# A change to a kernel

A Trainium2 kernel in raw Bass. Each change is traced through the code before it is run; then its result is given, and at the end why.

## The inputs

From the reference program:

~~~python
D_MODEL = 1024
BATCH = 1
SEQ = 512
DEPTH = 2
GRID_W = 64
CTX_LEN = 256
N_EVEN = (DEPTH + 1) // 2
N_ODD = DEPTH // 2
NORM_EPS = 1e-6
N_MOD = 6
SSD_WIDTH = D_MODEL
SSD_HEAD_DIM = 64
SSD_HEADS = SSD_WIDTH // SSD_HEAD_DIM
SSD_STATE = 128
SSD_GROUPS = 2
SSD_CONV = 3
SSD_CHUNK = 128
SSD_XBC = SSD_WIDTH + 2 * SSD_GROUPS * SSD_STATE
DT_PROJ_SCALE = 0.1
HY_WIDTH = D_MODEL
HY_SHORT = 3
HY_BANDS = 16
HY_EMB = 1 + 2 * HY_BANDS
HY_FFN = 64
HY_FAST_DECAY = 0.3
HY_SLOW_DECAY = 1.5
HY_DECAY_TARGET = 1e-2
COL_XBC = SSD_WIDTH
COL_DT = COL_XBC + SSD_XBC
COL_HY = COL_DT + 2 * SSD_HEADS
IN_COLS = COL_HY + 3 * HY_WIDTH
MIX_WIDTH = SSD_WIDTH + HY_WIDTH
ATTN_HEAD_DIM = 64
ATTN_Q_HEADS = 16
ATTN_KV_HEADS = 4
ATTN_GROUP = ATTN_Q_HEADS // ATTN_KV_HEADS
ATTN_Q_WIDTH = ATTN_Q_HEADS * ATTN_HEAD_DIM
ATTN_KV_WIDTH = ATTN_KV_HEADS * ATTN_HEAD_DIM
QKV_COLS = ATTN_Q_WIDTH + 2 * ATTN_KV_WIDTH
ATTN_SCALE = ATTN_HEAD_DIM ** -0.5
WINDOW = 128
ATTN_BLOCK = 128
~~~

The reference program's inputs, by name, type and shape:

~~~text
x: float32 [1, 512, 1024]
c: float32 [1, 1024]
ctx: float32 [1, 256, 1024]
c_ctx: float32 [1024]
ada_w: float32 [2, 1024, 6144]
ada_b: float32 [2, 6144]
norm1_g: float32 [2, 1024]
norm2_g: float32 [2, 1024]
hy_in_w: float32 [1, 1024, 5664]
ssd_conv_w: float32 [1, 3, 1536]
ssd_conv_b: float32 [1, 1536]
ssd_dt_bias: float32 [1, 2, 16]
ssd_a_log: float32 [1, 2, 16]
ssd_d: float32 [1, 16]
ssd_norm_g: float32 [1, 1024]
hy_conv_w: float32 [1, 3, 3072]
hy_conv_b: float32 [1, 3072]
hy_w1: float32 [1, 33, 64]
hy_b1: float32 [1, 64]
hy_w2: float32 [1, 64, 64]
hy_b2: float32 [1, 64]
hy_w3: float32 [1, 64, 64]
hy_b3: float32 [1, 64]
hy_w4: float32 [1, 64, 2048]
hy_freq: float32 [1, 3, 64]
hy_bias: float32 [1, 1024]
hy_out_w: float32 [1, 2048, 1024]
attn_qkv_w: float32 [1, 1024, 1536]
attn_sinks: float32 [1, 16]
attn_out_w: float32 [1, 1024, 1024]
ffn_w_in: float32 [2, 1024, 5632]
ffn_w_out: float32 [2, 2816, 1024]
final_g: float32 [1024]
~~~

## The kernel

This version passes the check below. Parts that the changes do not touch are left out, as marked.

~~~python
import concourse.bass as bass
import numpy as np
from concourse import mybir
from contextlib import ExitStack
D = 1024
LAT, CTX = 512, 256
TOK = LAT + CTX
P = 128
KT = D // P
HEADS, HD, GROUPS, STATE = 16, 64, 2, 128
XBC_BLKS = (D + 2 * GROUPS * STATE) // P
HY_FFN, HY_BANDS = 64, 16
# ... lines 13 to 15 left out
FB = FFN // P
FH = FB // 2
KV, QH = 4, 16
EPS = 1e-6
# ... lines 20 to 26 stand in the diff
HALF = JT // 2
DOWN = (6, 5)
SEGS = ((0, LAT), (LAT, TOK))
_cols = {}
_at = 0
for _n, _w in (("ada_b", 2 * 48), ("n1", 16), ("n2", 16), ("fin", 8), ("sng", 8), ("scw", 3 * 12), ("scb", 12),
               ("hcw", 3 * 24), ("hcb", 24), ("dskip", 8), ("cc", 16), ("sink", 16), ("dtb", 32), ("alog", 32),
               ("eps", 2)):
# ... lines 35 to 41 stand in the diff
        at[name] = len(jobs)
        jobs.extend(items)
    ada0 = [("ada", 0, n) for n in range(24)]
    ada1 = [("ada", 1, n) for n in range(24)]
# ... lines 46 to 55 left out
        for half in range(2):
# ... lines 57 to 59 left out
JOBS, AT = weight_jobs()
# ... lines 61 to 64 left out
    for kind, layer, _ in JOBS:
# ... lines 66 to 79 left out
PAIR = {g: n for n, g in enumerate([g for g, job in enumerate(JOBS) if job[0] == "ada"][::2])}
# ... lines 81 to 93 left out
class Count:
    def __init__(self, eng, sem):
        self.eng, self.sem, self.n, self.i, self.per = eng, sem, 0, None, 0
# ... lines 97 to 102 left out
    def link(self, ins):
        self.eng.wait_ge(self.sem, self.inc(ins))
    def enter(self, i, per):
        self.i, self.per, self.base = i, per, self.n
        if not isinstance(i, int):
            self.first = True
    def leave(self, times):
        assert self.n - self.base == self.per, (self.n - self.base, self.per)
        self.n = self.base + self.per * times
        self.i = None
def build_kernel(nc, A, out):
# ... lines 114 to 117 left out
    AX = mybir.AxisListType
    ctx = ExitStack()
    with ctx:
        def sb(name, shape):
            return ctx.enter_context(nc.sbuf_tensor(name, shape, f32))
        def sem(name):
            return ctx.enter_context(nc.semaphore(name))
        x_at = -(-nc.sbuf_base // 32) * 32
        Xt = sb("residual", [P, KT * TOK])
        X = Xt[:, :].rearrange("p (k t) -> p k t", k=KT)
        hn_at = -(-nc.sbuf_base // 32) * 32
# ... lines 129 to 135 stand in the diff
        MARK = sb("mark", [P, 2])
        GA = sb("gains", [P, 4, KT, 2])
        CS = sb("silu_c", [P, KT, 2])
        Tt = sb("temps", [P, 4 * TOK])
        r_at = -(-nc.sbuf_base // 32) * 32
        R = sb("phase", [P, 29184])
# ... lines 142 to 145 left out
        def part(name, base, at, *dims):
# ... lines 147 to 163 left out
        OTH = part("attended_hi", hn_at, 0, KT, LAT)
        OTL = part("attended_lo", r_at, 16896, KT, LAT)
        HN = HNt[:, :].rearrange("p (k t) -> p k t", k=KT)
        T = Tt[:, :].rearrange("p (k t) -> p k t", k=4)
        def region(at, *dims):
            n = 1
            for d in dims:
                n *= d
            names = "abcd"[:len(dims)]
            ap = R[:, at:at + n]
            if len(dims) == 1:
                return ap
            return ap.rearrange(f"p ({' '.join(names)}) -> p {' '.join(names)}",
                                **{names[i]: dims[i] for i in range(1, len(dims))})
        def inside(base, at, *dims):
            n = 1
            for d in dims:
                n *= d
            names = "abcd"[:len(dims)]
            ap = base[:, at:at + n]
            if len(dims) == 1:
                return ap
            return ap.rearrange(f"p ({' '.join(names)}) -> p {' '.join(names)}",
                                **{names[i]: dims[i] for i in range(1, len(dims))})
        KS = region(0, 2, 6, D)
        UT = region(12288, 6, KT, P)
        G = region(12288, KT, TOK)
# ... lines 191 to 203 left out
        FBV = inside(Xt, 2496, 9)
        ZT = inside(Xt, 2560, TOK)
        Z = region(0, KT, TOK)
        XBC = region(18432, XBC_BLKS, TOK)
        XT_ = region(6144, 6, KT, P)
        BT = region(27648, 6, 2, P)
        QT = region(0, KT, LAT)
# ... lines 211 to 223 stand in the diff
        XDE = inside(HNt, 4096, 1024)
        BST = [inside(HNt, 5120, 4, P), spare[:, 1024:1536].rearrange("p (a b) -> p a b", a=4)]
        CBM = inside(HNt, 5632, 2, 2, P)
        HST = inside(Tt, 0, 2, 1024)
        DTS = inside(Tt, 2048, 1024)
# ... lines 229 to 233 left out
        PS = ctx.enter_context(nc.psum_tensor("psum", [P, 8, 512], f32))
        PSF = PS[:, :, :].rearrange("p b c -> p (b c)")
# ... lines 236 to 242 left out
        def vec(name, n, w=1):
            return V[:, _cols[name] + n:_cols[name] + n + w]
        def dvec(name, base, i, step=1):
            at = i * step + (_cols[name] + base)
# ... lines 247 to 252 left out
        x_in, c_in, v_in, small_in, t3_in, t4_in, win_in, rope_in = (
            sem(n) for n in ("x_in", "c_in", "v_in", "small_in", "t3_in", "t4_in", "win_in", "rope_in"))
        silu_c, mods_a, mods_b = sem("silu_c_ready"), sem("mods_a_ready"), sem("mods_b_ready")
        gains_ready = sem("gains_ready")
        names = """filter_bias filter_mm filter_arg filter_reduced filter_sin
            kg_mm kg_free kg_sd kg_sq kg_ssq kg_root kg_order kd_mm kd_ev bias_in
            sq_ready sq_mm norm_sqrt norm_mul hn_ready conv_first
            u_ready tp_mm tp_copied u_mm u_prod p_ready inv_mm g_ready
            x_stored xt_mm xt_copied dt_mm dt_abs dt_exp dt_ready dec_mm dec_ready dx_ready states_zero
# ... lines 262 to 269 stand in the diff
         sq_ready, sq_mm, n_sqrt, n_mul, hn_ready, cv_act,
         u_ready, tp_mm, tp_copied, u_mm, u_prod, p_ready, inv_mm, g_ready,
         xs_ready, xt_mm, xt_copied, dt_mm, dta_raw, sp_exp, dt_a, dec_mm, dec_ready, dx_ready, st_zero,
# ... lines 273 to 280 stand in the diff
        def read(gs, i, b, eng):
            eng.wait_ge(pair_free[PLAN[gs[0]][b][0]], along([PLAN[g][b][1] + 1 for g in gs], i))
        def loops(eng, n, body, chain=None, per=0):
            if n == 0:
# ... lines 285 to 288 left out
            if chain is None:
                with eng.Fori(0, n) as i:
                    body(i)
                return
            with eng.Fori(0, n) as i:
# ... lines 294 to 299 stand in the diff
                body([first + r], 0, r)
            full = (count - peel) // SLOTS
            def turn(i):
                for r in range(SLOTS):
                    body([first + peel + n * SLOTS + r for n in range(full)], i, i * SLOTS + (peel + r))
            loops(eng, full, turn, chain, per)
# ... lines 306 to 314 left out
        def _(sp):
# ... lines 316 to 326 left out
            def run(first, end, old):
                full = (end - first) // SLOTS
                def turn(i):
                    for r in range(SLOTS):
                        load([first + n * SLOTS + r for n in range(full)], i, old)
                loops(sp, full, turn)
                for g in range(first + full * SLOTS, end):
                    load([g], 0, old)
            cuts = {0, SLOTS, G0 + 1, G0 + SLOTS, len(JOBS)}
# ... lines 336 to 338 left out
            cuts = sorted(cuts)
            for lo, hi in zip(cuts, cuts[1:]):
                run(lo, hi, "" if lo < SLOTS else "steps" if lo == G0 + 1 else "product")
            for half in range(2):
                ks = slice(half * KT // 2, (half + 1) * KT // 2)
                sp.wait_ge(fin_ready, (half + 1) * KT // 2)
                sp.dma_start(out[:, ks, :], HN[:, ks, 0:LAT]).then_inc(out_done, 16)
            sp.wait_ge(out_done, 32)
        @block.tensor
        def _(pe):
            mm = pe.matmul
# ... lines 350 to 434 left out
            rows = []
# ... lines 436 to 456 left out
            for c in range(2):
# ... lines 458 to 482 left out
                for f in range(6):
                    lat = f < 4
                    ts = range(4) if lat else range(4, 6)
                    L = LAT if lat else CTX
# ... lines 487 to 674 left out
            first = pair(pair_ready([G0], 0, 0))
            tiles([G0], first, 0, KT, mixed, SEGS, True, False, mixed_waits)
# ... lines 677 to 703 left out
            def rotated(b, n):
                read([AT["qkv"] + n // 2], 0, b, pe)
                if n:
                    pe.wait_ge(q_done, n)
                mm(PS[:, 6, :], C[:, ROT, :], T[:, b, 0:LAT], start=True, stop=True).then_inc(q_rot, 1)
# ... lines 709 to 714 left out
            for t in range(6):
                acc = PSF[:, 2048 + 256 * t:2048 + 256 * t + 256] if t < 4 else PS[:, 7, 256 * (t - 4):256 * (t - 3)]
                for k in range(KT):
# ... lines 718 to 721 left out
                    prev = mm(acc, h, wl, start=False, stop=False)
                    ins = mm(acc, l, wh, start=False, stop=k == KT - 1)
            prev.then_inc(blocks_done, 1)
            ins.then_inc(blocks_done, 1)
            for b in range(2):
                rotated(b, 8 + b)
            pe.wait_ge(k_done, 2)
# ... lines 729 to 796 stand in the diff
            feed_forward(1, 3, LS)
            norm_sum(4, LS)
        @block.scalar
        def _(act):
            ch = Count(act, a_ch)
            run = act.activation
            Id = ACT.Identity
            def apart():
                act.wait_ge(v_in, 16)
            act.dma_start(V[:, 0:VEC_W - 2], A["vec"]).then_inc(v_in, 16)
            act.dma_start(ZT[0:HY_EMB, :], A["zfeat"]).then_inc(small_in, 16)
            act.dma_start(W1S[0:HY_EMB, :], A["hy_w1"]).then_inc(small_in, 16)
            act.dma_start(WS[0:64, 0, :], A["hy_w2"]).then_inc(small_in, 16)
# ... lines 810 to 816 stand in the diff
            act.dma_start(WD[:, :, :], A["w_dt"]).then_inc(wdt_in, 16)
            act.wait_ge(v_in, 16)
            act.wait_ge(eps_ready, 1)
            run(CS[:, :, :], V[:, _cols["cc"]:_cols["cc"] + 16].rearrange("p (k c) -> p k c", c=2),
                ACT.Silu).then_inc(silu_c, 1)
            def copy_row(gs, i):
                act.wait_ge(blocks_done, along([2 * g + 4 for g in gs], i))
                first = len(gs) == 1 and PAIR[gs[0]] == 0
                if not first:
                    act.wait_ge(flipped, along([PAIR[g] for g in gs], i))
                run(ROWS[PAIR[gs[-1]] >= 8][0:2, :], PS[0:2, 6, :], ACT.Copy).then_inc(row_copied, 1)
            copy_row([AT["ada_a"]], 0)
            for layer in range(3):
                act.wait_ge(mlp_mm, layer + 1)
                act.wait_ge(fb_ready, 1)
                run(HF[0:64, layer, :], PSF[0:64, 0:TOK], Id, scale=FBV[0:64, layer:layer + 1],
                    bias=FBV[0:64, 6 + layer:7 + layer]).then_inc(mlp_arg, 1)
# ... lines 834 to 837 left out
            for c in range(2):
# ... lines 839 to 847 left out
                if c:
                    act.wait_ge(kg_mm, 12)
                    act.dma_start(X[:, :, :], A["xT"]).then_inc(x_in, 16)
                act.wait_ge(kg_ssq, c + 1)
                run(KR[0], PS[:, 4, 0:16], ACT.Sqrt, scale=0.5, bias=vec("eps", 0)).then_inc(kg_root, 1)
# ... lines 853 to 855 left out
                run(INV[:, :, :], PS[:, 4:6, :], ACT.Copy).then_inc(inv_ready, 1)
# ... lines 857 to 861 left out
            def root(segs=SEGS):
                n = 2 * segs[-1][1] // P
                run(RS[0][:, 0:n], NS[:, 0:n], ACT.Sqrt, scale=1.0 / D, bias=vec("eps", 0)).then_inc(n_sqrt, 1)
            def high_parts(muls, segs=SEGS, high=HNH):
                lo, hi = segs[0][0], segs[-1][1]
                for k in range(KT):
                    act.wait_ge(n_mul, muls + k + 1)
                    run(high[:, k, lo:hi], HN[:, k, lo:hi], ACT.Copy).then_inc(hn_hi, 1)
# ... lines 870 to 872 left out
            def conv_first(gs, i, b, wname, bname, blk, tbuf, wait=None):
# ... lines 874 to 878 left out
                run(T[:, tbuf, :], pair(u), Id, scale=blk(wname), bias=blk(bname)).then_inc(cv_act, 1)
            act.wait_ge(kd_mm, 24)
            act.dma_start(C4[:, :, :], A["tab4"].rearrange("p (a b) -> p a b", a=2)).then_inc(t4_in, 16)
# ... lines 882 to 943 left out
            for n in range(6):
# ... lines 945 to 963 left out
                if n == 3:
                    act.wait_ge(dec_mm, 1)
                    run(DEC, PS[:, 6, 0:384], ACT.Exp).then_inc(dec_ready, 1)
            act.wait_ge(blocks_done, 2 * G0)
            act.dma_start(X[:, :, :], A["xT"]).then_inc(x_in, 16)
            def place_b(s, d, t):
# ... lines 970 to 973 left out
                run(BST[d][:, 2:4, :], BT[:, bass.ds(t, 1), :, :].rearrange("p a b c -> p (a b) c"),
                    ACT.Copy).then_inc(s_bst, 1)
            def turn(s0, chunks, last):
                for d in range(2):
                    s = s0 + d
                    for b in range(4):
# ... lines 980 to 985 left out
                        run(LEB[:, r, :], PSF[:, 1024 * r:1024 * r + 1024], ACT.Exp).then_inc(s_exp, 1)
# ... lines 987 to 991 left out
            for k in range(KT):
                run(YGH[:, 1, k, :], G[:, k, :], ACT.Copy).then_inc(mix_hi, 1)
            for k in range(KT):
# ... lines 995 to 997 left out
                run(T[:, k % 2, :], XBC[:, k, :], ACT.Square).then_inc(sq_ready, 1)
            act.wait_ge(sq_mm, KT)
            run(T[:, 2, :], NP, ACT.Sqrt, scale=1.0 / D, bias=vec("eps", 0)).then_inc(n_sqrt, 1)
            for k in range(KT):
                act.wait_ge(n_mul, KT + k + 1)
                run(YGH[:, 0, k, :], XBC[:, k, :], ACT.Copy).then_inc(mix_hi, 1)
            def feed_forward(layer, n, segs):
# ... lines 1005 to 1008 left out
                lo, hi = segs[0][0], segs[-1][1]
                for half in range(2):
                    name = f"up{layer}{half}"
                    done = FH * (2 * layer + half)
                    def up(gs, i, r):
                        act.wait_ge(blocks_done, along([2 * g + 1 for g in gs], i))
                        act.wait_ge(pair_free[1], along([PLAN[g][1][1] for g in gs], i))
                        run(T[:, 0, lo:hi], pair(0)[:, lo:hi], ACT.Silu).then_inc(pair_free[0], 1)
                        read(gs, i, 1, act)
                        apart()
                        run(at_row(HIDH, r)[:, lo:hi], T[:, 1, lo:hi], ACT.Copy).then_inc(hid_hi, 1)
# ... lines 1020 to 1025 left out
            for n in range(5):
                g = AT["qkv"] + n
                w = LAT if n < 4 else TOK
                for b in range(2):
                    m = 2 * n + b
                    act.wait_ge(blocks_done, 2 * g + 1 + b)
                    if m >= 2:
                        act.wait_ge(q_done, m - 1)
                    run(T[:, b, 0:w], pair(b)[:, 0:w], ACT.Copy).then_inc(pair_free[b], 1)
            g = AT["qkv"] + 5
            act.wait_ge(blocks_done, 2 * g + 2)
# ... lines 1037 to 1082 stand in the diff
            root((SEGS[0],))
        @block.vector
        def _(dve):
            ch = Count(dve, v_ch)
            TS, TT, STT = dve.tensor_scalar, dve.tensor_tensor, dve.scalar_tensor_tensor
# ... lines 1088 to 1094 left out
            for layer in range(3):
# ... lines 1096 to 1101 left out
                TS(h, h, PI_IN, -PI_IN, ALU.min, ALU.max).then_inc(mlp_red, 1)
# ... lines 1103 to 1113 left out
            for c in range(2):
                for t in range(6):
                    n = 6 * c + t
                    if t == 0:
                        dve.wait_ge(win2_in if c else win_in, 16)
# ... lines 1119 to 1128 left out
                    TT(SD[:, 1, t, :], hf, hb, ALU.subtract).then_inc(kg_sd, 1)
                    dve.wait_ge(kg_sd, n + 1)
                dve.wait_ge(kg_root, c + 1)
                dve.wait_ge(bias2_in if c else bias_in, 16)
                dve.reciprocal(KR[1], KR[0]).then_inc(kg_rec, 1)
# ... lines 1134 to 1145 left out
            def norm(n, which=None, layer=0, shift=0, segs=SEGS, last=False):
                lo, hi = segs[0][0], segs[-1][1]
                dve.wait_ge(n_sqrt, n + 1)
                c = 2 * hi // P
                dve.reciprocal(RS[1][:, 0:c], RS[0][:, 0:c]).then_inc(n_rec, 1)
# ... lines 1151 to 1268 left out
            def at(ap3, t):
# ... lines 1270 to 1348 left out
            def res(name, layer, m, segs, squares=True):
                two = name == "out1"
                lo, hi = segs[0][0], segs[-1][1]
# ... lines 1352 to 1381 left out
            def feed_forward(layer, n, segs):
                norm(n + 1, 2 * layer + 1, layer, 3, segs)
                lo, hi = segs[0][0], segs[-1][1]
                for half in range(2):
                    name = f"{layer}{half}"
                    done = FH * (2 * layer + half)
                    def up(gs, i, r):
# ... lines 1389 to 1391 left out
                        TT(T[:, 1, lo:hi], T[:, 0, lo:hi], pair(1)[:, lo:hi], ALU.mult).then_inc(pair_free[1], 1)
                        dve.wait_ge(hid_hi, r + (done + 1))
                        TT(at_row(HIDL, r)[:, lo:hi], T[:, 1, lo:hi], at_row(HIDH, r)[:, lo:hi].bitcast(f32),
                           ALU.subtract).then_inc(hid_ready, 1)
# ... lines 1396 to 1404 left out
            for m in range(10):
# ... lines 1406 to 1413 left out
                TT(T[:, 2, 0:LAT], PS[:, 6, :], RC[:, 1, :], ALU.mult)
                ch.link(TT(T[:, 3, 0:LAT], T[:, b, 0:LAT], RC[:, 0, :], ALU.mult))
                dst = QT[:, m, :] if m < 8 else T[:, b, 0:LAT]
                TT(dst, T[:, 3, 0:LAT], T[:, 2, 0:LAT], ALU.add).then_inc(q_done, 1)
                dve.wait_ge(q_done, m + 1)
# ... lines 1419 to 1476 stand in the diff
        @block.gpsimd
        def _(pool):
            TT = pool.tensor_tensor
            pool.memset(vec("eps", 0), EPS).then_inc(eps_ready, 1)
            def add_ssq(c):
                for t in range(6):
# ... lines 1483 to 1485 left out
                    if t in (0, 4):
                        if c and t == 0:
                            pool.wait_ge(kg_ssq, 1)
                        TT(acc, SQ2[:, 0, :], SQ2[:, 1, :], ALU.add).then_inc(ssq_added, 1)
                        continue
                    pool.wait_ge(ssq_added, n)
                    TT(acc, acc, SQ2[:, 0, :], ALU.add).then_inc(g_ch, 1)
                    pool.wait_ge(g_ch, n - (c * 2 + (1 if t < 4 else 2)) + 1 - 0)
                    TT(acc, acc, SQ2[:, 1, :], ALU.add).then_inc(ssq_added, 1)
            add_ssq(0)
            pool.wait_ge(kg_free, 6)
            pool.dma_start(WIN[:, :, :], A["window"][:, 1, :, :]).then_inc(win2_in, 16)
            pool.wait_ge(kd_ev, 12)
            pool.dma_start(BB[:, :], A["hy_bias"][0:1, 512:1024].broadcast_to([P, 512])).then_inc(bias2_in, 16)
# ... lines 1500 to 1502 left out
            for k in range(KT):
                dst = T[:, 0 if k else 3, :]
                TT(dst, X[:, k, :], X[:, k, :], ALU.mult).then_inc(sq_order, 1)
                pool.wait_ge(sq_order, max(2 * k, 1))
                if k:
                    TT(T[:, 3, :], T[:, 3, :], T[:, 0, :], ALU.add).then_inc(sq_order, 1)
                    pool.wait_ge(sq_order, 2 * k + 1)
            pool.memset(vec("eps", 1), EPS).then_inc(sums_ready, 1)
            def low(gs, i, halves=(0, 1)):
                s = gs[0] % SLOTS
                for b in halves:
                    at = slice(HALF * b, HALF * b + width(gs[0], b))
                    pool.wait_ge(w_hi, along([2 * NTH[g] + b + 1 for g in gs], i))
                    TT(WL[:, s, at, :], W[:, s, at, :], WH[:, b, 0:width(gs[0], b), :].bitcast(f32),
                       ALU.subtract).then_inc(w_lo, 1)
# ... lines 1518 to 1521 left out
            def low_parts(n, segs=SEGS, high=HNH):
                lo, hi = segs[0][0], segs[-1][1]
# ... lines 1524 to 1528 left out
            TT(WDL[:, :, :], WD[:, :, :], WDH[:, :, :].bitcast(f32), ALU.subtract).then_inc(wdt_lo, 1)
            low([AT["uv"]], 0)
            low_parts(0, high=HNH0)
            def product(i, first):
# ... lines 1533 to 1537 left out
                TT(T[:, 2, :], T[:, 0, :], T[:, 1, :], ALU.mult).then_inc(u_ready, 1)
# ... lines 1539 to 1542 left out
            for c in range(2):
                for f in range(6):
# ... lines 1545 to 1548 left out
                    TT(ks, Tt[:, 1024:1536], Tt[:, 1536:2048], ALU.add).then_inc(p_ready, 1)
# ... lines 1550 to 1566 left out
            def to_end(s, d, t):
# ... lines 1568 to 1571 left out
                TT(XDE.rearrange("p (h c) -> p h c", h=HEADS), XDT[d].rearrange("p (h c) -> p h c", h=HEADS),
                   dec[:, bass.ds(t, 1), :].rearrange("p a b -> p (a b)").unsqueeze(2)
                   .broadcast_to([P, HEADS, HD]), ALU.mult).then_inc(s_xde, 1)
# ... lines 1575 to 1589 left out
            low([G0], 0)
            for n in range(2 * KT):
                j, k = (1, n) if n < KT else (0, n - KT)
                src = (G if j else XBC)[:, k, :]
# ... lines 1594 to 1599 stand in the diff
                    next_low(f"up{layer}{half}", FH, 1)
                    if layer == 1 and half == 1:
                        for r in range(7):
                            low([AT["down11"] + r + 1], 0)
                    else:
                        next_low(f"down{layer}{half}", 8)
            feed_forward(0, 1, SEGS)
# ... lines 1607 to 1621 stand in the diff
    c[:, KLTJ] = K < J
    c[:, LE] = K <= J
# ... lines 1624 to 1631 stand in the diff
            cols = []
            for L in (LAT, CTX):
                t, f = np.arange(L)[:, None] + shift, np.arange(L)[None, :] + 0.5
                m = fn(np.pi * t * f / L)
                cols.append(m.reshape(L // P, P, L).transpose(1, 0, 2).reshape(P, -1))
            parts.append(np.concatenate(cols, 1))
        return np.concatenate(parts, 1).astype(np.float32)
    f4 = np.float32
    feats, wins = [], []
    for L in (LAT, CTX):
        t = np.arange(L, dtype=f4)
        unit = t / f4(L - 1)
# ... lines 1644 to 1648 left out
        wins.append(w.reshape(L // P, P, 2, 512).transpose(1, 2, 0, 3))
    rows = LAT // GRID_W
    row = np.repeat(np.arange(rows), GRID_W).astype(f4)
    col = np.tile(np.arange(GRID_W), rows).astype(f4)
    inv = f4(ROPE_BASE) ** (-np.arange(16, dtype=f4) / f4(16))
    ang = np.zeros((P, LAT), f4)
# ... lines 1655 to 1661 stand in the diff
    def tiles(w, cols):
        return w[:, cols:cols + P].reshape(-1, P, P).transpose(1, 0, 2)
    hy, z0, x0 = a["hy_in_w"][0], 0, D
    h0 = D + XBC_BLKS * P + 2 * HEADS
    wall = np.zeros((len(JOBS), P, JT, P), np.float32)
    for g, (kind, layer, n) in enumerate(JOBS):
# ... lines 1668 to 1684 left out
        elif kind == "down":
            half, blk = n
# ... lines 1687 to 1702 left out
    vec = np.zeros((P, VEC_W - 2), np.float32)
# ... lines 1704 to 1741 left out
~~~

## The check

Each version is built for the chip and then run in the instruction-level simulator with its race detector on. The run must end, and the outputs must be finite and agree with the reference within bounds. A version can fail by a data race, a semaphore race, a deadlock, NaN or inf, wrong values, a read of memory that it has not written, or a refusal by the build. The simulator fills memory that was never written with NaN and refuses most reads of bytes that still belong to an earlier tile.

## Change 1, to the kernel above

~~~diff
--- before.py
+++ after.py
@@ -20,7 +20,7 @@
 GRID_W = 64
 ROPE_BASE = 10000.0
 ATTN_SCALE = 64 ** -0.5
-NEG = -1.0e30
+FAR = 1.0e30
 STEPS = 2 * TOK // P
 SLOTS = 3
 JT = 16
@@ -35,7 +35,7 @@
     _cols[_n] = _at
     _at += _w
 VEC_W = _at
-IDENT, ONES, KGTJ, KLTJ, LE, GE, ROT, MLEFT, MRIGHT = range(9)
+IDENT, ONES, KGTJ, KLTJ, LE, GE, ROT = range(7)
 def weight_jobs():
     jobs, at = [], {}
     def stage(name, items):
@@ -129,7 +129,7 @@
         HNt = sb("normed", [P, KT * TOK])
         w_at = -(-nc.sbuf_base // 32) * 32
         W = sb("weights", [P, SLOTS, JT, P])
-        C = sb("consts", [P, 9, P])
+        C = sb("consts", [P, 7, P])
         V = sb("vectors", [P, VEC_W])
         MOD = sb("mods", [P, 2, 48, 2])
         ROOTS = sb("filter_roots", [P, 32])
@@ -211,13 +211,14 @@
         KD = region(4096, KV, TOK)
         VT = region(7168, 6, 256)
         RC = region(8704, 2, LAT)
-        QG = region(9728, 2, LAT)
-        PR = region(10752, 2, 640)
-        PTS = region(12032, 2, 640)
-        OTOK = region(13312, 4, 4, HD)
-        AST = region(14336, 256)
-        KG = region(14592, TOK)
-        VG = region(15360, 6, HD)
+        MASK = region(9728, 640 + 512)
+        MS = region(10880, 4, 644)
+        EX = region(13456, 4, 644)
+        NEGM, SUMS4, REC = region(16032, 64), region(16096, 64), region(16160, 64)
+        RBS = region(16288, 256)
+        OF = region(16544, 256)
+        PT = [region(23040, 4, 640), inside(Tt, 0, 4, 640)]
+        NSINK = region(16224, 16)
         LEB = inside(HNt, 1024, 2, 1024)
         spare = W[:, (G0 + 2) % SLOTS, :, :].rearrange("p a b -> p (a b)")
         XDT = [inside(HNt, 3072, 1024), spare[:, 0:1024]]
@@ -262,8 +263,8 @@
             step_at step_seg step_exp step_mc step_y step_cb step_cbm step_xdt step_xde step_st step_added
             step_state step_b yz_ready yn_ready
             q_rot q_done k_done v_done
-            at_q at_s at_neg at_sink at_exp at_pt at_ptc at_pv at_o at_ot at_otc
-            fin_ready out_done eps_ready win2_in bias2_in at_group
+            at_nsink at_s at_max at_sink at_exp at_pt at_even at_odd at_pv at_rec at_rb at_rbs at_o
+            fin_ready out_done eps_ready win2_in bias2_in mask_in
             n_rec n_spread kg_rec kg_spread inv_ready sq_order dta_split wdt_in wdt_hi wdt_lo row_copied flipped sums_ready norm_summed hn_hi hid_hi hid_ready ssq_added mixed_hi mixed_lo at_othi at_otlo"""
         (fb_ready, mlp_mm, mlp_arg, mlp_red, mlp_sin,
          kg_mm, kg_free, kg_sd, kg_sq, kg_ssq, kg_root, kg_ord, kd_mm, kd_ev, bias_in,
@@ -273,8 +274,8 @@
          s_at, s_seg, s_exp, s_mc, s_y, s_cb, s_cbm, s_xdt, s_xde, s_st, s_yadd,
          s_stf, s_bst, yz_ready, yn_ready,
          q_rot, q_done, k_done, v_done,
-         at_q, at_s, at_neg, at_sinkexp, at_exp, at_pt, at_ptc, at_pv, at_o, at_ot, at_otc,
-         fin_ready, out_done, eps_ready, win2_in, bias2_in, at_group,
+         at_nsink, at_s, at_max, at_sink, at_exp, at_pt, at_even, at_odd, at_pv, at_rec, at_rb, at_rbs, at_o,
+         fin_ready, out_done, eps_ready, win2_in, bias2_in, mask_in,
          n_rec, n_spread, kg_rec, kg_spread, inv_ready, sq_order, dta_split, wdt_in, wdt_hi, wdt_lo, row_copied, flipped, sums_ready, n_summed, hn_hi, hid_hi, hid_ready, ssq_added, mix_hi, mix_lo, at_othi, at_otlo) = (sem(n) for n in names.split())
         def at_row(ap, k):
             return ap[:, bass.ds(k, 1), :].rearrange("p a b -> p (a b)")
@@ -294,6 +295,11 @@
                 chain.enter(i, per)
                 body(i)
                 chain.leave(n)
+        def unit(n):
+            item, j, e = n // 4, n % 4 // 2, n % 2
+            g, b = divmod(item, 4)
+            lo, hi = max(b - 1, 0), min(b + 2, 4)
+            return item, g, b, j, e, lo, hi - lo
         def job_turns(eng, name, count, body, chain=None, per=0, peel=0):
             first = AT[name]
             for r in range(peel):
@@ -729,68 +735,70 @@
             pe.wait_ge(v_done, 2)
             for u in range(2):
                 pe.wait_ge(pair_free[u], uses(u, AT["out1"]))
-            def attend(i, first):
-                pe.wait_ge(at_q, i + 1)
-                def scores(n):
-                    b, h = divmod(n, 4)
-                    lo, hi = max(b - 1, 0) * P, min(b + 2, 4) * P
-                    w = hi - lo
-                    c0 = 512 - w
-                    r = n % 2
-                    if not (first and n < 2):
-                        pe.wait_ge(at_exp, i * 16 + (n - 1))
-                    S = PSF[:, 1024 * r:1024 * r + 768]
-                    p0 = 64 * (h % 2)
-                    q = QG[p0:p0 + 64, h // 2, b * P:b * P + P]
-                    mm(S[:, c0:512], q, KG[p0:p0 + 64, lo:hi], start=True, stop=False)
-                    if b > 0:
-                        mm(S[:, c0:c0 + P], C[:, IDENT, :], C[:, MLEFT, :], start=False, stop=b == 3)
-                    if b < 3:
-                        mm(S[:, 384:512], C[:, IDENT, :], C[:, MRIGHT, :], start=False, stop=True)
-                    mm(S[:, 512:768], q, KG[p0:p0 + 64, LAT:TOK], start=True, stop=True).then_inc(at_s, 1)
-                def flip(n):
-                    b = n // 4
-                    w = (min(b + 2, 4) - max(b - 1, 0)) + 2
-                    pe.wait_ge(at_exp, i * 16 + (n + 1))
-                    if not (first and n == 0):
-                        pe.wait_ge(at_ptc, i * 16 + n)
-                    for t in range(w):
-                        ins = pe.transpose(PSF[:, 2048 + t * P:2048 + t * P + P], PR[:, n % 2, t * P:t * P + P],
-                                           C[:, IDENT, :])
-                    ins.then_inc(at_pt, 1)
-                def values(n):
-                    b, h = divmod(n, 4)
-                    lo, w = max(b - 1, 0), (min(b + 2, 4) - max(b - 1, 0)) + 2
-                    pe.wait_ge(at_ptc, i * 16 + (n + 1))
-                    if h == 0 and not (first and b == 0):
-                        pe.wait_ge(at_o, i * 4 + b)
-                    for t in range(w):
-                        kt = lo + t if t < w - 2 else 4 + t - (w - 2)
-                        ins = mm(PS[:, 6, 64 * h:64 * h + 64], PTS[:, n % 2, t * P:t * P + P],
-                                 VG[:, kt, :],
-                                 start=t == 0, stop=t == w - 1)
+            def score_pair(p):
+                _, g, b, j, _, lo, nl = unit(2 * p)
+                w = nl * P
+                cuts = [(0, w, lo * P)] + ([(w, 512, LAT), (512, 640, LAT + P)] if nl == 3 else [(w, 512, LAT)])
+                for c, (at0, at1, key) in enumerate(cuts):
+                    for e in range(2):
+                        if c == 0 and p:
+                            pe.wait_ge(at_max, 2 * p - 1 + e)
+                        rows = slice(64 * e, 64 * e + 64)
+                        ins = mm(PSF[:, 1024 * e + at0:1024 * e + at1], QT[rows, 2 * g + j, b * P:b * P + P],
+                                 KD[rows, g, key:key + at1 - at0], start=c in (0, 2), stop=c in (len(cuts) - 1, 1))
+                        if c == len(cuts) - 1:
+                            ins.then_inc(at_s, 1)
+            def flip(n):
+                _, g, b, j, e, lo, nl = unit(n)
+                pe.wait_ge(at_exp, n + 1)
+                if n:
+                    pe.wait_ge(at_even if n % 2 else at_odd, (n + 1) // 2)
+                for t in range(nl + 2):
+                    ins = pe.transpose(PSF[:, 2048 + t * P:2048 + t * P + P],
+                                       EX[:, n % 4, 1 + t * P:1 + t * P + P], C[:, IDENT, :])
+                ins.then_inc(at_pt, 1)
+            def values(item, part):
+                _, g, b, _, _, lo, nl = unit(4 * item)
+                nt = nl + 2
+                if part == 0:
+                    pe.wait_ge(at_even, 2 * item + 2)
+                    pe.wait_ge(at_odd, 2 * item + 2)
+                    if item:
+                        pe.wait_ge(at_o, item)
+                for t in range(0, 2) if part == 0 else range(2, nt):
+                    kt = lo + t if t < nl else 4 + t - nl
+                    for e in range(2):
+                        heads_e = PT[item % 2].rearrange("p (j e) c -> p j e c", e=2)[:, :, e, t * P:t * P + P]
+                        ins = mm(PS[64 * e:64 * e + 64, 6, 0:256].rearrange("p (j c) -> p j c", j=2),
+                                 VT[:, kt, 64 * g:64 * g + 64], heads_e, start=t == 0, stop=t == nt - 1)
+                if part:
                     ins.then_inc(at_pv, 1)
-                def out_t(b):
-                    pe.wait_ge(at_o, i * 4 + (b + 1))
-                    if not (first and b == 0):
-                        pe.wait_ge(at_otlo, i * 4 + b)
-                    for j in range(2):
-                        ins = pe.transpose(PS[:, 7, j * P:j * P + P],
-                                           OTOK[:, b, 2 * j:2 * j + 2, :].rearrange("p a b -> p (a b)"),
-                                           C[:, IDENT, :])
-                    ins.then_inc(at_ot, 1)
-                for n in range(16 + 3):
-                    if n < 16:
-                        scores(n)
-                    if 1 <= n <= 16:
-                        flip(n - 1)
-                    if 2 <= n <= 17:
-                        values(n - 2)
-                    if n >= 6 and (n - 6) % 4 == 0:
-                        out_t((n - 6) // 4)
-            attend(0, True)
-            with pe.Fori(1, KV) as i:
-                attend(i, False)
+            def spread_sums(item):
+                pe.wait_ge(at_rec, item + 1)
+                if item:
+                    pe.wait_ge(at_rbs, item)
+                for h in range(4):
+                    j, e = divmod(h, 2)
+                    ins = mm(PS[64 * e:64 * e + 64, 7, j * P:j * P + P],
+                             REC[:, 4 * item + h:4 * item + h + 1].broadcast_to([P, 64]), C[:, IDENT, :],
+                             start=True, stop=True)
+                ins.then_inc(at_rb, 1)
+            for p in range(32 + 5):
+                if p < 32:
+                    score_pair(p)
+                if 1 <= p <= 32:
+                    flip(2 * p - 2)
+                item = (p - 3) // 2
+                if 0 <= item < 16 and p % 2:
+                    values(item, 0)
+                item = (p - 4) // 2
+                if 0 <= item < 16 and p % 2 == 0:
+                    values(item, 1)
+                if 1 <= p <= 32:
+                    flip(2 * p - 1)
+                item = (p - 3) // 2
+                if 0 <= item < 16 and p % 2:
+                    spread_sums(item)
             pe.wait_ge(at_otlo, 16)
             for n in range(4):
                 two_blocks([AT["out1"] + n], 0, lambda k: (OTH[:, k, :], OTL[:, k, :]), LS)
@@ -810,7 +818,7 @@
             act.dma_start(WS[0:64, 1, :], A["hy_w3"]).then_inc(small_in, 16)
             act.dma_start(FBV[0:64, 0:6], A["hy_fb"]).then_inc(small_in, 16)
             act.dma_start(W4[0:64, :], A["hy_w4"]).then_inc(small_in, 16)
-            act.dma_start(C[:, :, :], A["const"].rearrange("p (a b) -> p a b", a=9)).then_inc(c_in, 16)
+            act.dma_start(C[:, :, :], A["const"].rearrange("p (a b) -> p a b", a=7)).then_inc(c_in, 16)
             act.dma_start(WIN[:, :, :], A["window"][:, 0, :, :]).then_inc(win_in, 16)
             act.dma_start(BB[:, :], A["hy_bias"][0:1, 0:512].broadcast_to([P, 512])).then_inc(bias_in, 16)
             act.dma_start(C3[:, :, :], A["tab3"].rearrange("p (a b) -> p a b", a=2)).then_inc(t3_in, 16)
@@ -1037,46 +1045,44 @@
             run(VT[:, 0:4, :], PSF[:, 2048:3072].rearrange("p (t c) -> p t c", t=4), ACT.Copy).then_inc(v_done, 1)
             act.wait_ge(blocks_done, 2 * g + 2)
             run(VT[:, 4:6, :], PS[:, 7, :].rearrange("p (t c) -> p t c", t=2), ACT.Copy).then_inc(v_done, 1)
-            def attend(i, first):
-                act.wait_ge(q_done, 10)
-                if not first:
-                    act.wait_ge(at_pv, i * 16)
-                act.wait_ge(k_done, 2)
-                act.wait_ge(v_done, 2)
-                apart()
-                at = i * 4 + _cols["sink"]
-                run(AST[:, 200:204], V[:, bass.ds(at, 4)], ACT.Copy).then_inc(at_group, 1)
-                run(KG, KD[:, bass.ds(i, 1), :].rearrange("p a b -> p (a b)"), ACT.Copy)
-                run(VG[:, :, :], VT[:, :, bass.ds(i * 64, 64)], ACT.Copy)
-                src = QT[:, bass.ds(i * 2, 2), :] if not isinstance(i, int) else QT[:, 2 * i:2 * i + 2, :]
-                run(QG[:, :, :], src, ACT.Copy).then_inc(at_q, 1)
-                act.wait_ge(at_group, i + 1)
-                def probs(n):
-                    b, h = divmod(n, 4)
-                    w = (min(b + 2, 4) - max(b - 1, 0) + 2) * P
-                    c0 = 768 - w
-                    act.wait_ge(at_neg, i * 16 + (n + 1))
-                    if not (first and n < 2):
-                        act.wait_ge(at_pt, i * 16 + (n - 1))
-                    r = n % 2
-                    run(AST[:, 64 + n:65 + n], AST[:, 200 + h:201 + h], ACT.Exp, bias=AST[:, 32 + n:33 + n]) \
-                        .then_inc(at_sinkexp, 1)
-                    run(PR[:, r, 0:w], PSF[:, 1024 * r + c0:1024 * r + 768], ACT.Exp, scale=ATTN_SCALE,
-                        bias=AST[:, 32 + n:33 + n], accum_out=AST[:, 96 + n:97 + n]).then_inc(at_exp, 1)
-                def out_copy(b):
-                    act.wait_ge(at_ot, i * 4 + (b + 1))
-                    apart()
-                    run(OTH[:, bass.ds(i * 2, 2), b * P:b * P + P],
-                        PS[:, 7, 0:256].rearrange("p (a c) -> p a c", a=2), ACT.Copy).then_inc(at_othi, 1)
-                for n in range(16 + 3):
-                    if n < 16:
-                        probs(n)
-                    if n >= 7 and (n - 7) % 4 == 0:
-                        out_copy((n - 7) // 4)
-                out_copy(3)
-            attend(0, True)
-            with act.Fori(1, KV) as i:
-                attend(i, False)
+            def probs(n):
+                item, g, b, j, e, lo, nl = unit(n)
+                act.wait_ge(at_max, n + 1)
+                act.wait_ge(at_sink, g + 1)
+                if n >= 4:
+                    act.wait_ge(at_pt, n - 3)
+                w = (nl + 2) * P + 1
+                run(EX[:, n % 4, 0:w], MS[:, n % 4, 0:w], ACT.Exp, scale=-1.0, bias=NEGM[:, n:n + 1],
+                    accum_out=SUMS4[:, n:n + 1]).then_inc(at_exp, 1)
+            def keys_even(n):
+                item, g, b, j, e, lo, nl = unit(n)
+                act.wait_ge(at_pt, n + 1)
+                if item >= 2:
+                    act.wait_ge(at_pv, item - 1)
+                w = (nl + 2) * P
+                run(PT[item % 2][:, 2 * j, 0:w], PSF[:, 2048:2048 + w], ACT.Copy).then_inc(at_even, 1)
+            def sums_copy(item):
+                act.wait_ge(at_rb, item + 1)
+                if item:
+                    act.wait_ge(at_o, item)
+                run(RBS, PS[:, 7, 0:256], ACT.Copy).then_inc(at_rbs, 1)
+            def out_high(item):
+                g, b = divmod(item, 4)
+                act.wait_ge(at_o, item + 1)
+                run(OTH[:, 2 * g:2 * g + 2, b * P:b * P + P], OF.rearrange("p (j c) -> p j c", j=2), ACT.Copy) \
+                    .then_inc(at_othi, 1)
+            for p in range(32 + 5):
+                if 1 <= p <= 32:
+                    keys_even(2 * p - 2)
+                item = (p - 4) // 2
+                if 0 <= item < 16 and p % 2 == 0:
+                    sums_copy(item)
+                if p < 32:
+                    probs(2 * p)
+                    probs(2 * p + 1)
+                item = (p - 5) // 2
+                if 0 <= item < 16 and p % 2:
+                    out_high(item)
             feed_forward(1, 3, (SEGS[0],))
             sqrt_table()
             act.wait_ge(n_summed, 5)
@@ -1419,58 +1425,52 @@
                 if m >= 8:
                     for g in range(2):
                         for half in range(2):
-                            ins = dve.tensor_copy(KD[64 * half:64 * half + 64, 2 * b + g, :],
-                                                  T[64 * g:64 * g + 64, b, :])
+                            ins = TS(KD[64 * half:64 * half + 64, 2 * b + g, :],
+                                     T[64 * g:64 * g + 64, b, :], -1.0, None, ALU.mult)
                     ins.then_inc(k_done, 1)
-            def attend(i, first):
-                def row_max(n):
-                    b, h = divmod(n, 4)
-                    w = (min(b + 2, 4) - max(b - 1, 0) + 2) * P
-                    r = n % 2
-                    dve.wait_ge(at_s, i * 16 + (n + 1))
-                    ch.link(dve.tensor_reduce(AST[:, n:n + 1], PSF[:, 1024 * r + 768 - w:1024 * r + 768], AX.X, ALU.max))
-                    at = i * 4 + (_cols["sink"] + h)
-                    sink = V[:, bass.ds(at, 1)]
-                    ch.link(TS(AST[:, 16 + n:17 + n], AST[:, n:n + 1], ATTN_SCALE, sink, ALU.mult, ALU.max))
-                    TS(AST[:, 32 + n:33 + n], AST[:, 16 + n:17 + n], -1.0, None, ALU.mult).then_inc(at_neg, 1)
-                def keys(n):
-                    b = n // 4
-                    w = (min(b + 2, 4) - max(b - 1, 0) + 2) * P
-                    dve.wait_ge(at_pt, i * 16 + (n + 1))
-                    if not (first and n < 2):
-                        dve.wait_ge(at_pv, i * 16 + (n - 1))
-                    dve.tensor_copy(PTS[:, n % 2, 0:w], PSF[:, 2048:2048 + w]).then_inc(at_ptc, 1)
-                def out_low(b):
-                    dve.wait_ge(at_othi, i * 4 + (b + 1))
-                    rows = slice(b * P, b * P + P)
-                    TT(OTL[:, bass.ds(i * 2, 2), rows], PS[:, 7, 0:256].rearrange("p (a c) -> p a c", a=2),
-                       OTH[:, bass.ds(i * 2, 2), rows].bitcast(f32), ALU.subtract).then_inc(at_otlo, 1)
-                def outputs(b):
-                    dve.wait_ge(at_pv, i * 16 + (4 * b + 4))
-                    c = 4 * b
-                    ch.link(TT(AST[:, 112 + c:116 + c], AST[:, 64 + c:68 + c], AST[:, 96 + c:100 + c], ALU.add))
-                    ch.link(dve.reciprocal(AST[:, 128 + c:132 + c], AST[:, 112 + c:116 + c]))
-                    if not first:
-                        dve.wait_ge(at_ot, i * 4 + (b - 3))
-                    TT(OTOK[:, b, :, :], PS[:, 6, 0:256].rearrange("p (h c) -> p h c", h=4),
-                       AST[:, 128 + c:132 + c].unsqueeze(2).broadcast_to([P, 4, HD]), ALU.mult).then_inc(at_o, 1)
-                for n in range(16 + 3):
-                    if n < 16:
-                        row_max(n)
-                    if 1 <= n <= 16:
-                        keys(n - 1)
-                    if n >= 8 and n % 4 == 0:
-                        out_low(n // 4 - 2)
-                    if n >= 5 and (n - 5) % 4 == 0:
-                        outputs((n - 5) // 4)
-                out_low(3)
-            attend(0, True)
-            with dve.Fori(1, KV) as i:
-                ch.enter(i, 2 * 16 + 2 * 4)
-                ch.n -= ch.per
-                ch.base = ch.n
-                attend(i, False)
-                ch.leave(KV)
+            dve.wait_ge(v_in, 16)
+            TS(NSINK, vec("sink", 0, 16), -1.0, None, ALU.mult).then_inc(at_nsink, 1)
+            dve.wait_ge(at_nsink, 1)
+            dve.wait_ge(mask_in, 16)
+            def row_max(n):
+                item, g, b, j, e, lo, nl = unit(n)
+                w = (nl + 2) * P
+                at0 = 0 if nl == 3 else P if b == 0 else 640
+                h = 4 * g + n % 4
+                dve.wait_ge(at_s, 2 * (n // 2) + 1 + e)
+                if n >= 4:
+                    dve.wait_ge(at_exp, n - 3)
+                dve.tensor_tensor_reduce(MS[:, n % 4, 1:1 + w], PSF[:, 1024 * e:1024 * e + w], MASK[:, at0:at0 + w],
+                                         ATTN_SCALE, NSINK[:, h:h + 1], ALU.add, ALU.min,
+                                         NEGM[:, n:n + 1]).then_inc(at_max, 1)
+            def keys_odd(n):
+                item, g, b, j, e, lo, nl = unit(n)
+                dve.wait_ge(at_pt, n + 1)
+                if item >= 2:
+                    dve.wait_ge(at_pv, item - 1)
+                w = (nl + 2) * P
+                dve.tensor_copy(PT[item % 2][:, 2 * j + 1, 0:w], PSF[:, 2048:2048 + w]).then_inc(at_odd, 1)
+            def sums_root(item):
+                dve.wait_ge(at_exp, 4 * item + 4)
+                dve.reciprocal(REC[:, 4 * item:4 * item + 4], SUMS4[:, 4 * item:4 * item + 4]).then_inc(at_rec, 1)
+            def outputs(item):
+                dve.wait_ge(at_pv, item + 1)
+                dve.wait_ge(at_rbs, item + 1)
+                if item:
+                    dve.wait_ge(at_otlo, item)
+                TT(OF, PS[:, 6, 0:256], RBS, ALU.mult).then_inc(at_o, 1)
+            for p in range(32 + 5):
+                if p < 32:
+                    row_max(2 * p)
+                    row_max(2 * p + 1)
+                item = (p - 2) // 2
+                if 0 <= item < 16 and p % 2 == 0:
+                    sums_root(item)
+                item = (p - 4) // 2
+                if 0 <= item < 16 and p % 2 == 0:
+                    outputs(item)
+                if 1 <= p <= 32:
+                    keys_odd(2 * p - 1)
             res("out1", 1, 2, (SEGS[0],))
             feed_forward(1, 3, (SEGS[0],))
             norm(5, segs=(SEGS[0],), last=True)
@@ -1594,6 +1594,12 @@
                 pool.wait_ge(mix_hi, n + 1)
                 TT(YGL[j][:, k, :], src, YGH[:, j, k, :].bitcast(f32), ALU.subtract).then_inc(mix_lo, 1)
             next_low("out0", 8, 2)
+            def out_low(item):
+                g, b = divmod(item, 4)
+                pool.wait_ge(at_othi, item + 1)
+                rows = slice(b * P, b * P + P)
+                TT(OTL[:, 2 * g:2 * g + 2, rows], OF.rearrange("p (j c) -> p j c", j=2),
+                   OTH[:, 2 * g:2 * g + 2, rows].bitcast(f32), ALU.subtract).then_inc(at_otlo, 1)
             def feed_forward(layer, n, segs):
                 low_parts(n, segs)
                 for half in range(2):
@@ -1607,15 +1613,26 @@
             low_parts(2)
             pool.wait_ge(blocks_done, 2 * AT["qkv"])
             pool.dma_start(RC[:, :, :], A["rope"].rearrange("p (a b) -> p a b", a=2)).then_inc(rope_in, 16)
+            pool.dma_start(MASK, A["amask"]).then_inc(mask_in, 16)
             for r in range(6):
                 low([AT["qkv"] + r + 1], 0)
+            pool.wait_ge(at_nsink, 1)
+            for g in range(KV):
+                if g:
+                    pool.wait_ge(at_exp, 16 * g)
+                pool.tensor_copy(MS[:, :, 0], NSINK[:, 4 * g:4 * g + 4]).then_inc(at_sink, 1)
+                for b in range(4):
+                    item = 4 * g + b
+                    if item:
+                        out_low(item - 1)
+            out_low(15)
             for r in range(4):
                 low([AT["out1"] + r + 1], 0)
             feed_forward(1, 3, (SEGS[0],))
 def _constants():
     k = np.arange(P)
     K, J = k[:, None], k[None, :]
-    c = np.zeros((P, 9, P), np.float32)
+    c = np.zeros((P, 7, P), np.float32)
     c[:, IDENT] = K == J
     c[:, ONES] = 1
     c[:, KGTJ] = K > J
@@ -1624,8 +1641,8 @@
     c[:, GE] = K >= J
     for m in range(P):
         c[m + 16 if m % 32 < 16 else m - 16, ROT, m] = -1 if m % 32 < 16 else 1
-    c[:, MLEFT] = np.where(J >= K, 0, NEG)
-    c[:, MRIGHT] = np.where(J <= K, 0, NEG)
+    left, right, none = np.where(J >= K, 0, FAR), np.where(J <= K, 0, FAR), np.zeros((P, P))
+    amask = np.concatenate([left, none, right, none, none, left, none, none, none], 1).astype(np.float32)
     def table(shift):
         parts = []
         for fn in (np.cos, np.sin):
@@ -1655,7 +1672,7 @@
     for m in range(P):
         ang[m] = (row if m % 64 < 32 else col) * inv[m % 16]
     rope = np.concatenate([np.cos(ang), np.sin(ang)], 1)
-    return {"const": c.reshape(P, 9 * P), "tab3": table(0.0), "tab4": table(0.5),
+    return {"amask": amask, "const": c.reshape(P, 7 * P), "tab3": table(0.0), "tab4": table(0.5),
             "zfeat": np.concatenate(feats, 1).astype(f4), "window": np.concatenate(wins, 2).astype(f4),
             "rope": rope.astype(f4)}
 def _layout(a):
~~~

### Trace

1. The diff, in order.
   - `NEG` becomes `FAR`. The constants shrink from 9 tables to 7, in `C`, its DMA and `_constants`.
   - New regions in `R`: `MASK` 9728, `MS` 10880, `EX` 13456, `NEGM`/`SUMS4`/`REC` 16032 to 16224, `NSINK` 16224, `RBS` 16288, `OF` 16544, `PT[0]` 23040. `PT[1]` is in `Tt` at 0.
   - The attention semaphores are renamed; new ones are `at_nsink at_max at_sink at_even at_odd at_rec at_rb at_rbs mask_in`.
   - `unit(n)` maps 64 units to 16 items.
   - PE: `score_pair` (banks 0-3), `flip` (4-5), `values` (6), `spread_sums` (7).
   - ACT: `probs`, `keys_even`, `sums_copy`, `out_high`.
   - DVE: negated `KD`, `NSINK`, `row_max`, `keys_odd`, `sums_root`, `outputs`.
   - Pool: the mask DMA, a sink copy per group, `out_low`.
   - Host: `amask`.

2. Space and extents. `MASK` ends at 9728+1152 = 10880, `MS` at 10880+2576 = 13456, `EX` at 16032, `NSINK` at 16240, `RBS` at 16544, `OF` at 16800, below `OTL` at 16896. `OTL` ends at 20992, and `PT[0]` spans 23040..25600 of 29184. `PT[1]` needs 2560 of the 3072 in `Tt`. `C` shrinks. No overlap among the new buffers. Some of what else holds 23040 upward is in omitted lines.

3. Mask offsets. `amask` has nine blocks: left, none, right, none, none, left, none, none, none = 1152 columns. For nl=3, at0=0 gives left, none, right, none, none. For b=0, at0=128 gives none, right, none, none. For b=3, at0=640 gives left, none, none, none. All match the key order in `score_pair`. Sign: `KD` carries -k, so MS = -scaled score, made very large where masked, NEGM is a min seeded by -sink, and `scale=-1.0` with bias NEGM gives exp(score - max). Consistent, taking the printed argument order of `tensor_tensor_reduce` at face value.

4. Does `score_pair` lose partial sums? For nl=3 the cuts are (0,384), (384,512) and (512,640), starting at c=0 and c=2. The c=1 matmul does not start, but its columns were cleared by c=0's start over the bank. The Trainium skill's PSUM page says a `first_mm` clears the whole 2 KiB bank over the written quadrants and that a clear bit means overwrite. Correct values. For nl=2 the cuts are (0,256) and (256,512), also sound. The last cut increments `at_s` once per e.

5. Scores and maxima. `row_max(n)` waits for `at_s` >= 2*(n//2)+1+e = n+1. PE at p=1 waits for `at_max` 1, then 2, before rewriting banks 0-1 and 2-3. At p=31 it waits for 61 and 62. `MS` slot n%4 is reused after `at_exp` >= n-3, and `EX` after `at_pt` >= n-3. Both orders close.

6. Flips. n=1 waits for `at_even` 1, n=2 for `at_odd` 1, n=63 for `at_even` 32. Each transposed tile leaves banks 4-5 before the next arrives. `PT[item % 2]` is rewritten only after `at_pv` >= item-1, which covers item-2. The one `at_pv` increment is on the last matmul, and the TensorE page says matmuls complete in program order.

7. Banks 6 and 7. `values(item, 0)` waits for `at_o` item before restarting bank 6, and e selects separate quadrants, so the starts do not disturb each other. `spread_sums` waits for `at_rbs` item. `outputs` reads one PSUM operand, bank 6, with `RBS` from SBUF: legal. Pool touches only SBUF (`OF`, `OTH`, `OTL`, `MS`, `NSINK`): legal.

8. First trips. PE p=3: `values(0, 0)` needs `at_even` 2 and `at_odd` 2, from `keys_even(2)` and `keys_odd(3)` at p=2. `spread_sums(0)` needs `at_rec` 1 from DVE p=2, which needs `at_exp` 4 from ACT p=1. ACT p=4 does `sums_copy(0)`; DVE p=4 does `outputs(0)`; ACT p=5 does `out_high(0)`. These first trips advance.

9. Does Pool's one stream keep up with the group change? Its order:
   - g=0: copy, `at_sink`=1; item 0 does nothing; items 1, 2 and 3 do `out_low(0)`, `out_low(1)` and `out_low(2)`.
   - g=1: `pool.wait_ge(at_exp, 16 * g)`, copy, `at_sink`=2; item 4 does `out_low(3)`.

   So `at_sink`=2 comes only after `out_low(2)`, which opens with `pool.wait_ge(at_othi, item + 1)`, i.e. `at_othi` >= 3.

10. Who raises `at_othi` to 3? ACT runs `out_high(item)` with `item = (p - 5) // 2` on odd p: item 0 at p=5, item 1 at p=7, item 2 at p=9. No other printed line increments `at_othi`.

11. What does ACT do before p=9? At p=8 it issues `keys_even(14)`, `sums_copy(2)`, then `probs(16)`. `unit(16)` gives item=4 and g=1, so `act.wait_ge(at_sink, g + 1)` needs `at_sink` >= 2. `probs(16)` precedes `out_high(2)` in the ACT stream, whose queue is strict FIFO by the Trainium skill's PSUM page. Thus ACT at p=8 waits for `at_sink` 2, while Pool in `out_low(2)` waits for `at_othi` 3, which ACT gives only at p=9. A cycle of two.

12. Could either wait be met otherwise? `at_sink` is incremented only on the Pool copy in the printed attention code, once per group. `at_exp` 16 itself is reachable, since `probs(15)` is at p=7. But Pool reaches that wait only after `out_low(2)`. No alternative exists.

13. Is the point reached? `sums_copy(2)` at ACT p=8 needs `at_rb` 3, from PE p=7, and `at_o` 2, from DVE p=6. DVE `outputs(1)` at p=6 needs `at_otlo` 1, from `out_low(0)` after ACT p=5. `keys_even(14)` needs `flip(14)` at PE p=8, which needs `at_exp` 15 from ACT p=7 and `at_odd` 7 from `keys_odd(13)` at DVE p=7. `probs(16)`'s other waits, `at_max` 17 and `at_pt` 13, come from DVE p=8 and PE p=7. Everything else advances, so execution stops exactly there.

14. Earlier hazards. `PT[1]` in `Tt` is written by ACT after `at_pt` 5; PE issued those flips after `pe.wait_ge(k_done, 2)`, so DVE's reads of `T` are over. `MASK` is loaded after `blocks_done` 2*AT["qkv"], and DVE waits for `mask_in` 16. `NSINK` is waited for by both DVE and Pool. No earlier fault is visible.

15. Weighing. The data orders and values traced hold up. The cycle at the first group boundary depends only on program order in ACT and Pool, so it is met on every schedule. The forecast is a hang at unit 16, with ACT waiting for `at_sink` and Pool for `at_othi`. The remaining risk is an earlier refusal of an operand form such as that of `tensor_tensor_reduce`, on which the Trainium skill does not say.

Verdict before the run: it deadlocks (chance of passing: 3 in 100).

### Result

The version deadlocked.

~~~text
DeadlockException: Deadlock detected!
simulate(): machine quiescent with 17 timeline(s) still parked — deadlock:
  core 0 I-10032: parked on SemWait { wait: SyncWait { sync_type: semaphore, id: 189, ant_name: Some("at_sink"), wait_mode: sem_ge_imm, wait_value: Some(2), wait_reg: None }, receive_overhead_ns: 4 }
  core 0 I-12702: parked on SemWait { wait: SyncWait { sync_type: semaphore, id: 191, ant_name: Some("at_pt"), wait_mode: sem_ge_imm, wait_value: Some(18), wait_reg: None }, receive_overhead_ns: 11 }
  core 0 I-14400: parked on SemWait { wait: SyncWait { sync_type: semaphore, id: 225, ant_name: Some("at_othi"), wait_mode: sem_ge_imm, wait_value: Some(3), wait_reg: None }, receive_overhead_ns: 35 }
[cut]
~~~

## Trying a fix

Steps 9 to 12 found this: `at_sink` >= 2 is `probs(16)` on ACT, `at_othi` >= 3 is `out_low(2)` on Pool. `at_pt` >= 18 is DVE's `keys_odd(17)`, a follower. The rest is cut. Pool's group copy must precede `out_low(4 * g - 2)`.

~~~diff
--- before.py
+++ after.py
@@ -1624,6 +1624,7 @@
                 for b in range(4):
                     item = 4 * g + b
-                    if item:
-                        out_low(item - 1)
+                    if item > 1:
+                        out_low(item - 2)
+            out_low(14)
             out_low(15)
             for r in range(4):
~~~

Copy g now follows `out_low(4 * g - 3)`, whose `out_high` ACT issues at p = 8g - 1, before `probs(16 * g)`. The loop covers items 0 to 13 and two calls finish, so `at_otlo` still reaches 16. `outputs(4 * g - 2)` needs only `out_low(4 * g - 3)`, already done. The copy still waits for `at_exp` 16g. The main risk is a hidden overlap of `PT[0]` with left-out buffers, seen only past the hang. Chance of passing: 84 in 100.

The patched version passed the check.

The run confirms that the hang is gone and that no second fault shows in the simulator; the patched version was not run on a chip. The patch cures the fault and gives up nothing: `out_low(4 * g - 2)` now follows the wait for `at_exp` 16g, which ACT reaches before `out_high(4 * g - 2)` anyway. In the forecast, "needs only" is too narrow: `outputs` also waits for `at_pv` and `at_rbs`. No other place needs mending.

## Why change 1 failed

The rule comes from the code: each engine's waits stand in program order, so a value that Pool supplies must not stand behind a Pool wait for something ACT issues only after using that value. Before the change ACT copied each group's sinks itself, at the head of `attend`, and Pool had no part in attention, so no such cycle could form. Both waits stand in the two engines' program order whatever the timing, so a chip would hang too (not run).

The trace in hindsight. The forecast was right, and steps 9 to 11 decided it. Recounting `keys_even(14)`, `sums_copy(2)` and `outputs(1)` in step 13 gives the same numbers. One slip, without effect: step 1 lists `at_sink` among the new semaphores, but `at_sink` already stood in the old `names` string, bound there to the variable `at_sinkexp`; only the variable `at_sink` is new. Step 2 left some of `PT[0]`'s other holders to omitted lines, and step 3 took the `tensor_tensor_reduce` argument order at face value. The failing run got past the build, so the refusal doubted in step 15 did not occur; the patched version's pass supports both points in the simulator.

To carry over. When a helper engine both feeds a loop on another engine once per group and consumes that loop's delayed output, compare program positions at each group boundary: no consume placed before the feed may need output that the loop issues after its wait for that feed.
